# A change to a kernel

A Trainium2 kernel in raw Bass. Each change is traced through the code before it is run; then its result is given, and at the end why.

## The inputs

From the reference program:

~~~python
D_MODEL = 1024
BATCH = 1
SEQ = 1024
DEPTH = 2
N_MIXERS = 2
EPS = 1e-6
A_EXPAND = 2
A_WIDTH = A_EXPAND * D_MODEL
A_CHUNK = 128
A_HEADS = 16
A_HEAD_DIM = A_WIDTH // A_HEADS
B_GROUPS = ((128, 1), (512, 4), (2048, 16))
B_N_GROUPS = len(B_GROUPS)
B_HEADS = 16
B_HEAD_DIM = 64
B_WIDTH = B_HEADS * B_HEAD_DIM
B_QKV = B_N_GROUPS * 3 * B_WIDTH
B_TOTAL_HEADS = B_N_GROUPS * B_HEADS
REL_BUCKETS = 32
REL_EXACT = 8
REL_MAX_DISTANCE = 1024
N_A_LAYERS = (DEPTH + 1) // 2
N_B_LAYERS = DEPTH // 2
NEG_INF = -1e30
DEPTH_2 = 1
N_META = 16
CHUNK = 128
PAD = CHUNK - N_META
HEAD_DIM = 64
SB_HEADS = 4
SB_W = SB_HEADS * HEAD_DIM
SSD_HEADS = 8
SSD_W = SSD_HEADS * HEAD_DIM
SSD_GROUPS = 2
SSD_STATE = 128
SSD_CONV = 4
SSD_CONV_DIM = SSD_W + 2 * SSD_GROUPS * SSD_STATE
HG_HEADS = 4
HG_DK = 64
HG_DV = 64
HG_W = HG_HEADS * HG_DV
D_MIX = SB_W + SSD_W + HG_W
D_FF = 4 * D_MODEL
TINY = 1e-30
_first_inputs = second_inputs
_narrow_inputs = second_inputs
def setup_inputs(seed=0):
    out = dict(first_inputs(seed))
    for name, value in second_inputs(seed + 1).items():
        if name != "x":
            out[name + "_2"] = value
    return out
def setup_inputs(seed=0):
    import zlib
    import numpy as np
    out = dict(_drawn_inputs(seed))
    spreads = {}
    factors = {'ssd_D_2': 29.437}
    for name, (base, spread) in spreads.items():
        noise = np.random.default_rng([zlib.crc32(name.encode()), seed]).standard_normal(out[name].shape)
        drawn = base * np.exp(spread * noise) if base else spread * noise
        out[name] = jnp.asarray(drawn.astype(out[name].dtype))
    for name, factor in factors.items():
        out[name] = (out[name] * factor).astype(out[name].dtype)
    return out
~~~

## The kernel

This version passes the check below. Parts that the changes do not touch are left out, as marked.

~~~python
from contextlib import ExitStack
import numpy as np
import concourse.bass as bass
import concourse.mybir as mybir
F32 = mybir.dt.float32
F32R = mybir.dt.float32r
ACT = mybir.ActivationFunctionType
ALU = mybir.AluOpType
AX = mybir.AxisListType
P = 128
T = 1024
D = 1024
KT = D // P
EPS = 1e-6
HALF = 512
class Stage:
# ... lines 17 to 30 left out
    def sem(self, name):
        self.used.append(self.nc.alloc_semaphore(f"{self.name}_{name}"))
        return self.used[-1]
    def sems(self, name, n):
        return [self.sem(f"{name}{i}") for i in range(n)]
# ... lines 36 to 50 left out
        self.eng, self.sem, self.base, self.n = eng, sem, 0, 0
# ... lines 52 to 59 left out
class Stream:
    def __init__(self, st, buffers):
        self.nc, self.raw, self.hi, self.lo, self.uses, self.ran = st.nc, [], [], [], [], []
        self.loaded, self.hi_done, self.lo_done, self.multiplied = [], [], [], []
        for b in range(buffers):
            self.buffer(st, b)
    def buffer(self, st, b):
# ... lines 67 to 69 left out
        for sems, name in ((self.loaded, "loaded"), (self.hi_done, "hi_done"), (self.lo_done, "lo_done"), (self.multiplied, "multiplied")):
            sems.append(st.sem(f"w_{name}{b}"))
        self.uses.append(0)
        self.ran.append(0)
    def drop(self):
        for t in (self.raw, self.hi, self.lo, self.loaded, self.hi_done, self.lo_done, self.multiplied, self.uses, self.ran):
# ... lines 76 to 80 left out
    def left(self, eng, b, n):
        wait(eng, self.multiplied[b], self.ran[b] + n)
    def load(self, sp, b, n, src, dst=None):
# ... lines 84 to 86 left out
    def split_hi(self, act, b, n, free=None):
        act.wait_ge(self.loaded[b], 16 * (self.uses[b] + n) + 16)
        wait(act, *(free or (self.multiplied[b], self.ran[b] + n)))
# ... lines 90 to 106 left out
META = 16
U_SQ, U_SK = 8, 10
A_HEADS = 16
# ... lines 110 to 127 left out
        return tuple(st.sb(part, [P, KT, HALF], F32R) for part in ("hi", "lo"))
# ... lines 129 to 138 left out
class Pairs:
    BLOCKS = ("a11", "s2", "s3", "a12", "s1", "a22", "s4")
    N = 7
    def __init__(self, st, slots, raws, spare):
# ... lines 143 to 145 left out
        self.first_in, self.second_in = st.sems("p_first", 2), st.sems("p_second", 2)
        self.summed, self.hi_done, self.lo_done, self.multiplied = (st.sem(f"p_{n}") for n in ("summed", "hi_done", "lo_done", "multiplied"))
# ... lines 148 to 153 left out
    def load(self, sp, j, one, two):
        wait(sp, self.lo_done, self.N * (j - 1))
# ... lines 156 to 168 left out
        self.nc.vector.tensor_tensor(first[:, 0:HALF], first[:, 0:HALF], self.spare[:, :], ALU.add).then_inc(self.summed, 1)
    def add_four(self, dve, j):
        first, second = self.raws[j % 2]
        dve.wait_ge(self.summed, 4 * j + 3)
        self.nc.vector.tensor_tensor(first[:, HALF:], first[:, HALF:], first[:, 0:HALF], ALU.add).then_inc(self.summed, 1)
    def split_hi(self, act, j, i):
        n, name = self.N * j + i, self.BLOCKS[i]
        if name in ("a11", "a12"):
            act.wait_ge(self.first_in[j % 2], 16 * (j // 2) + 16)
        elif name == "a22":
            act.wait_ge(self.second_in[j % 2], 16 * (j // 2) + 16)
        else:
            act.wait_ge(self.summed, 4 * j + {"s1": 1, "s3": 2, "s2": 3, "s4": 4}[name])
        wait(act, self.multiplied, n - self.slots + 1)
        self.nc.scalar.activation(self.hi[n % self.slots][:, :], self.source(j, i), ACT.Copy).then_inc(self.hi_done, 1)
    def split_lo(self, dve, j, i):
        n = self.N * j + i
        dve.wait_ge(self.hi_done, n + 1)
        self.nc.vector.tensor_tensor(self.lo[n % self.slots][:, :], self.source(j, i), self.hi[n % self.slots][:, :].bitcast(F32),
                                     ALU.subtract).then_inc(self.lo_done, 1)
    def products(self, out, n, block, start, ks=range(KT // 2)):
        b = n % self.slots
        for k in ks:
            cols = slice(k * P, k * P + P)
            for m, (wp, ap) in enumerate(((self.hi, block[0]), (self.lo, block[0]), (self.hi, block[1]))):
                last = self.nc.tensor.matmul(out, wp[b][:, cols], ap[:, k, :], start=start and k == 0 and m == 0,
                                             stop=k == KT // 2 - 1 and m == 2, skip_group_check=True)
        return last
def gmlp(nc, a, w, hi, lo, x_kept, inv, vhat, y_dram, vecs, tiles, ident, ones, yo, norms, blocks, y_of, over_w):
    H = A_HEADS
    x = yo
    first_half, second_half = slice(0, HALF), slice(HALF, T)
    halves = (first_half, second_half)
    with Stage(nc, "ag") as st:
        with Stage(nc, "ae") as early:
            acc, squares = early.sb("acc", [P, T]), [early.sb(f"sq{b}", [P, T]) for b in range(2)]
        y_early = half_tiles(nc, "ye")
        blocks = dict(blocks)
        for name in ("b11", "t2"):
            blocks[name] = tuple(st.sb(f"{name}_{part}", [P, KT // 2, HALF], F32R) for part in ("hi", "lo"))
        with Stage(nc, "al") as late:
            blocks["b22"] = tuple(late.sb(f"b22_{part}", [P, KT // 2, HALF], F32R) for part in ("hi", "lo"))
            gu, tg, th, sv = (late.sb(n, [P, T]) for n in ("gu", "tg", "th", "sv"))
        with Stage(nc, "ao") as outs:
            sq = [outs.sb(f"sq{b}", [P, HALF]) for b in range(2)]
            scr = outs.sb("scr", [P, 3 * T])
            y_next = tuple(outs.sb(f"y_{part}", [P, KT, HALF], F32R) for part in ("hi", "lo"))
        vst = st.sb("vst", [P, 2, 4, KT, P])
        first, second, spare, v = over_w
        pairs = Pairs(st, 4, ((w.raw[0], w.raw[1]), (first, second)), spare)
        stats = st.sb("stats", [P, KT * 4, 6])
        n2, n3 = inv[:, first_half], inv[:, second_half]
        ws = ident
        bs = cbt = st.sb("bs", [P, P])
        gain = st.sb("gain", [P, KT])
        ln_g = st.sb("ln_g", [P, H])
        ln_b = st.sb("ln_b", [P, H])
        mv = st.sb("mv", [P, KT, 2])
        sd = st.sb("sd", [P, KT])
        rms_col = st.sb("rms_col", [P, KT])
        inv_col = st.sb("inv_col", [P, KT])
        rstd = st.sb("rstd", [P, KT])
        shift = st.sb("shift", [P, KT])
        eps = st.sb("eps", [P, 1])
        bank = [st.ps(f"bank{i}", [P, HALF]) for i in range(8)]
        bx, by, bz, bw = (b[:, :] for b in bank[0:4])
        z, sg, cs, total = bank[0:4], bank[4:6], bank[6], bank[7]
        s_x = st.sems("x_in", KT)
        s_norms = st.sem("norms_in")
        s_gain, s_eps, s_cst, s_lnp, s_hi, s_lo, s_sq, s_acc, s_tot, s_rms, s_icol, s_irow = (
            st.sem(n) for n in ("gain_in", "eps_s", "cst_in", "lnp_in", "hi_s", "lo_s", "sq_s", "acc_s", "tot_s", "rms_s", "icol_s", "irow_s"))
        s_bin_v, s_bmm, s_bv, s_bout, s_xin, s_ev, s_ysq, s_yacc, s_ytot, s_yln, s_inv = (
            st.sem(n) for n in ("bv_in", "bv_mm", "bv_s", "bv_out", "x_again", "y_out", "ysq_s", "yacc_s", "ytot_s", "yln_s", "inv_s"))
        s_vmm, s_gelu, s_bn, s_mv, s_sd, s_rstd, s_shift = (st.sem(n) for n in ("vmm", "gelu_s", "bn_s", "mv_s", "sd_s", "rstd_s", "shift_s"))
        s_vst = st.sems("v_stored", 2)
        s_vin, s_win, s_bin, s_vn, s_sg, s_cbt, s_th, s_th1, s_th2, s_s, s_y, s_yout = (
# ... lines 245 to 251 stand in the diff
        NV = len(v_units)
        v_pairs = NV // 2
        order, count = {}, 0
        for f, ms in passes:
            for m in ms:
                count += 1
                order[f, m] = count
        outs = [(h, c) for h in range(2) for c in range(KT)]
        NO = len(outs)
        n_all = v_pairs + NO
        quarter = {"b11": (slice(0, 4), first_half), "t2": (slice(0, 4), first_half), "t4": (slice(0, 4), first_half),
                   "t3": (slice(0, 4), second_half), "t1": (slice(0, 4), second_half),
                   "b21": (slice(4, 8), first_half), "b22": (slice(4, 8), second_half)}
        made_hi = ("b11", "t2", "b22", "t3", "b21", "t1", "t4")
        made_lo = ("b11", "t2", "b22", "t3", "t1", "b21", "t4")
        needs = {"t2": 4, "t3": 2, "t1": 6, "t4": 8}
        PRODUCTS = (("b11", bx, True), ("t2", by, True), ("t3", bz, True), ("b21", bx, False), ("t1", bw, True), ("t4", bz, False), ("b22", bw, False))
        def part_of(name, c):
            ks, cols = quarter[name]
            return x[:, ks.start + 2 * c:ks.start + 2 * c + 2, cols]
        def y_tiles(h, k):
            if h == 0:
                return (y_early, k) if k < KT else (y_of["mid"], k - KT)
            return (y_next, k) if k < KT else (y_early, k - KT)
        splits = [(0, k, 2) for k in range(0, H - 2, 2)] + [(0, H - 2, 1), (0, H - 1, 1)] + [(1, k, 2) for k in range(0, H, 2)]
        split_of = {(h, k + e): n for n, (h, k, ne) in enumerate(splits) for e in range(ne)}
        def y_split(n):
            h, k, ne = splits[n]
            tile, at = y_tiles(h, k)
            raw = y_of["raw"] if h == 0 else y_of["late"]
            return [t[:, at:at + ne, :] for t in tile], raw[:, k:k + ne, :]
        hot, far, table = scr[0:REL_BUCKETS, 0:BV], scr[0:B_HEADS, BV:2 * BV], scr[0:REL_BUCKETS, 2 * BV:2 * BV + 3 * B_HEADS]
        row = lambda t, j: bass.AP(t.tensor, j * P, [[0, P], [1, P]])
        @block.sync
        def _(sp):
            def load_v(u):
                f, ms, kp, pi = v_units[u]
                b, n = u % 2, u // 2
                w.load(sp, b, n, a["w_v"][4 * f:4 * f + 4, :, kp * 2 * P:(kp + 1) * 2 * P].rearrange("u p c -> p u c"),
                       w.raw[b][:, :].rearrange("p (u c) -> p u c", u=4))
            def load_x(k):
                sp.dma_start(x[:, k, :], a["x"][:, k, :]).then_inc(s_x[k], 16)
            def load_head(j):
                wait(sp, s_sg, j)
                sp.dma_start(v[:, :], vhat[j].rearrange("q m d -> q (m d)")).then_inc(s_vin, 16)
                sp.dma_start(ws[:, :], a["ws_t"][j]).then_inc(s_win, 16)
                wait(sp, s_s, 2 * j)
                sp.dma_start(bs[:, :], row(a["b_s"], j)).then_inc(s_bin, 16)
            def load_pair(j):
                u = 24 * (j // KT) + 2 * (j % KT)
                pairs.load(sp, j, a["w_ug"][u], a["w_ug"][u + 1])
            def load_out(b, n):
                w.load(sp, b, v_pairs + n, a["w_ug"][24 * b + 16 + outs[n][1]])
            sp.dma_start(gain[:, :], a["pre0"]).then_inc(s_gain, 16)
            load_x(0)
            load_v(0)
            load_x(1)
            load_v(1)
            for k in range(2, KT):
                load_x(k)
            sp.dma_start(ones, a["cst"][:, P:2 * P]).then_inc(s_cst, 16)
            sp.dma_start(ln_g[:, :], a["ln_g"].rearrange("(j p) -> p j", p=P), allow_slow_non_contiguous=True).then_inc(s_lnp, 16)
            sp.dma_start(ln_b[:, :], a["ln_b"].rearrange("(j p) -> p j", p=P), allow_slow_non_contiguous=True).then_inc(s_lnp, 16)
            for u in range(2, NV):
                load_v(u)
            for name, t in norms.items():
                sp.dma_start(t, a[name]).then_inc(s_norms, 16)
            for b in range(2):
                sp.wait_ge(w.lo_done[b], v_pairs)
            load_pair(0)
            for b in range(2):
                w.left(sp, b, v_pairs)
            sp.wait_ge(s_vst[0], 16)
            sp.wait_ge(s_vst[1], 16)
            load_head(0)
            load_pair(1)
# ... lines 328 to 336 stand in the diff
                        sp.wait_ge(s_vst[b], 32)
                if j == H - 1:
                    sp.wait_ge(pairs.lo_done, Pairs.N * (H - 1))
                    for b in range(2):
                        load_out(b, 0)
                if j:
                    load_head(j)
                    store_y(j - 1)
                if j + 2 < H:
                    load_pair(j + 2)
# ... lines 347 to 362 stand in the diff
            sp.wait_ge(s_norms, 16 * len(norms))
        @block.scalar
        def _(act):
            nc.scalar.preload_act_table_set(SQRT_SET)
            act.wait_ge(s_gain, 16)
            def part(k):
                act.wait_ge(s_x[k], 16)
                nc.scalar.activation(hi[:, k, :], x[:, k, :], ACT.Identity, scale=gain[:, k:k + 1]).then_inc(s_hi, 1)
            def square(k):
                wait(act, s_acc, max(1, k - 2) if k >= 2 else 0)
                nc.scalar.activation(squares[k % 2][:, :], x[:, k, :], ACT.Square).then_inc(s_sq, 1)
            def geluses(pi):
                f, ms = passes[pi]
                if f >= 2:
                    act.wait_ge(s_vst[f % 2], 16)
                    act.wait_ge(s_bn, 8 * (f - 1))
                for m in ms:
                    if m == ms[-1]:
                        w.left(act, 1, 2 * pi + 2)
                    else:
                        act.wait_ge(s_vmm, order[f, m] - pi)
                    nc.scalar.activation(vst[:, f % 2, :, m, :], bank[m][:, :].rearrange("p (j d) -> p j d", j=4),
                                         ACT.Gelu_apprx_tanh, scale=inv_col[:, m:m + 1]).then_inc(s_gelu, 1)
                if pi >= 1:
                    act.wait_ge(s_gelu, 8 * (f + 1))
                    act.dma_start(vhat[4 * f:4 * f + 4].rearrange("j q m d -> q j (m d)"),
                                  vst[:, f % 2, :, :, :].rearrange("p j m d -> p j (m d)")).then_inc(s_vst[f % 2], 16)
            def block_hi(name):
                for c in range(2):
                    act.wait_ge(*((s_sums, needs[name]) if name in needs else (s_xn, KT)))
                    if name == "b22":
                        act.wait_ge(s_vst[0], 32)
                        act.wait_ge(s_bn, 8 * 3)
                    nc.scalar.activation(blocks[name][0][:, 2 * c:2 * c + 2, :], part_of(name, c), ACT.Copy).then_inc(s_bhi, 1)
            w.split_hi(act, 0, 0)
            part(0)
            square(0)
            part(1)
            w.split_hi(act, 1, 0)
            square(1)
            for k in range(2, KT):
                part(k)
                if k == 5:
                    w.split_hi(act, 0, 1)
                square(k)
            w.split_hi(act, 1, 1)
            for u in range(3, NV):
                if u + 1 < NV:
                    w.split_hi(act, (u + 1) % 2, (u + 1) // 2)
                if u == 3:
                    act.wait_ge(s_eps, 1)
                    act.wait_ge(s_tot, 1)
                    nc.scalar.activation(rms_col[:, :], bank[4][:, 0:KT], ACT.Sqrt, bias=eps[:, :], scale=1.0 / D).then_inc(s_rms, 1)
                    act.wait_ge(s_tot, 2)
                    for h in range(2):
                        nc.scalar.activation(inv[:, halves[h]], bank[5 + h][:, :], ACT.Sqrt, bias=eps[:, :],
                                             scale=1.0 / D).then_inc(s_rms, 1)
                    nc.scalar.preload_act_table_set(GELU_SET)
                    act.wait_ge(s_icol, 1)
                if u == 13:
                    block_hi("b11")
                if u == 15:
                    block_hi("t2")
                if u == 17:
                    block_hi("b22")
                if u == NV - 1:
                    pairs.split_hi(act, 0, 0)
                    w.left(act, 0, v_pairs)
                    block_hi("t3")
                    pairs.split_hi(act, 0, 1)
                    pairs.split_hi(act, 0, 2)
                    block_hi("b21")
                    block_hi("t1")
                    pairs.split_hi(act, 0, 3)
                if u % 4 == 3:
                    geluses(v_units[u][3])
            def normalise(j):
                act.wait_ge(s_vin, 16 * j + 16)
                for m in range(KT):
                    last = nc.scalar.activation(v[:, m * P:m * P + P], v[:, m * P:m * P + P], ACT.Identity, bias=shift[:, m:m + 1],
                                                scale=rstd[:, m:m + 1])
                last.then_inc(s_vn, 1)
            def value(j):
                act.wait_ge(pairs.multiplied, Pairs.N * j + 4)
                wait(act, s_th2, j)
                if j == 0:
                    act.wait_ge(s_vst[1], 32)
                    act.wait_ge(s_bn, 8 * 4)
                nc.scalar.activation(gu[:, first_half], bx, ACT.Gelu_apprx_tanh).then_inc(s_c11, 1)
            def first_product(j):
                act.wait_ge(pairs.multiplied, Pairs.N * j + 1)
                wait(act, s_c12, j)
                nc.scalar.activation(n2, bx, ACT.Copy).then_inc(s_x11, 1)
            def value_late(j):
                act.wait_ge(s_c12, j + 1)
                nc.scalar.activation(gu[:, second_half], gu[:, second_half], ACT.Gelu_apprx_tanh).then_inc(s_gu, 1)
            def gate(j):
                act.wait_ge(s_c21, j + 1)
                wait(act, s_y, j)
                wait(act, s_yout, 16 * j)
                nc.scalar.activation(th[:, :], tg[:, :], ACT.Tanh, scale=-0.5).then_inc(s_th, 1)
            def y_upper(n):
                (y_hi, y_lo), raw = y_split(n)
                h, k, ne = splits[n]
                if h == 0:
# ... lines 468 to 474 stand in the diff
                        w.left(act, 0, v_pairs + KT)
                nc.scalar.activation(y_hi, raw, ACT.Copy).then_inc(s_yhi, 1)
            w.left(act, 1, v_pairs)
            block_hi("t4")
            first_product(0)
            for i in range(4, 7):
                pairs.split_hi(act, 0, i)
            value(0)
            nc.scalar.preload_act_table_set(SQRT_SET)
            act.wait_ge(s_mv, 1)
            nc.scalar.activation(sd[:, :], mv[:, :, 1:2].rearrange("p m a -> p (m a)"), ACT.Sqrt, bias=eps[:, :]).then_inc(s_sd, 1)
            nc.scalar.preload_act_table_set(GELU_SET)
            pairs.split_hi(act, 1, 0)
            act.wait_ge(s_shift, 1)
            normalise(0)
            for i in range(1, 3):
                pairs.split_hi(act, 1, i)
            for j in range(1, H):
                last = j == H - 1
                pairs.split_hi(act, j, 3)
                value_late(j - 1)
                first_product(j)
                pairs.split_hi(act, j, 4)
                gate(j - 1)
                pairs.split_hi(act, j, 5)
                normalise(j)
                pairs.split_hi(act, j, 6)
                if last:
                    for n in range(4):
                        y_upper(n)
                value(j)
                if not last:
                    for i in range(3):
                        pairs.split_hi(act, j + 1, i)
                else:
                    for n in range(4, 7):
                        y_upper(n)
                    act.wait_ge(pairs.lo_done, Pairs.N * H)
                    for b in range(2):
                        w.split_hi(act, b, v_pairs)
                    y_upper(7)
            value_late(H - 1)
            gate(H - 1)
            nc.scalar.preload_act_table_set(EXP_LN)
            y_upper(8)
            def inverse(h):
                act.wait_ge(s_ytot, h + 1)
                nc.scalar.activation(inv[:, halves[h]], total[:, :], ACT.Ln, bias=eps[:, :], scale=1.0 / D).then_inc(s_yln, 1)
                act.wait_ge(s_yln, h + 1)
                nc.scalar.activation(inv[:, halves[h]], inv[:, halves[h]], ACT.Exp, scale=-0.5).then_inc(s_inv, 1)
            for n, (h, c) in enumerate(outs):
                w.split_hi(act, 0, v_pairs + n + 1)
                if n in (3, 4, 5, 6):
                    y_upper(9 + n - 3)
                if n == KT - 1:
                    for i in range(4):
                        y_upper(13 + i)
                w.split_hi(act, 1, v_pairs + n + 1)
                if n == KT:
                    inverse(0)
                nc.scalar.activation(yo[:, c, halves[h]], z[n % 4][:, :], ACT.Copy).then_inc(s_ev, 1)
                if c >= 2:
                    act.wait_ge(s_yacc, (KT - 2) * h + c - 1)
                elif h:
                    act.wait_ge(s_ytot, h)
                nc.scalar.activation(sq[c % 2][:, :], z[n % 4][:, :], ACT.Square).then_inc(s_ysq, 1)
            inverse(1)
        @block.tensor
        def _(pe):
            for u, (f, ms, kp, pi) in enumerate(v_units):
                b, n = u % 2, u // 2
                w.upper(pe, b, n)
                wk = [t[b][:, :].rearrange("p (u k f) -> p k u f", u=4, k=2) for t in (w.hi, w.lo)]
                if u == 0:
                    pe.wait_ge(s_hi, 1)
                    for m in ms:
                        nc.tensor.matmul(bank[m][:, :], hi[:, 0, m * P:m * P + P], wk[0][:, 0], start=True, stop=False)
# ... lines 552 to 575 left out
                last.then_inc(w.multiplied[b], 1)
# ... lines 577 to 596 left out
            for j in range(H):
                for i, (name, out, start) in enumerate(PRODUCTS):
                    n = Pairs.N * j + i
# ... lines 600 to 620 left out
                    last.then_inc(pairs.multiplied, 1)
                    if i == 0 and j:
                        gating(j - 1)
            gating(H - 1)
            def out(n, b, ks):
                h, c = outs[n]
                for k in ks:
                    pe.wait_ge(s_ylo, split_of[h, k] + 1)
                    (y_hi, y_lo), at = y_tiles(h, k)
                    ws_ = slice((k % KT) * P, (k % KT + 1) * P)
                    for m, (wp, yp) in enumerate(((w.hi, y_hi), (w.lo, y_hi), (w.hi, y_lo))):
                        last = nc.tensor.matmul(z[n % 4][:, :], wp[b][:, ws_], yp[:, at, :], start=(k == 0 and m == 0), stop=(k == H - 1 and m == 2),
                                                skip_group_check=True)
                if ks[-1] in (KT - 1, H - 1):
                    last.then_inc(w.multiplied[b], 1)
# ... lines 636 to 640 left out
            lower, upper = tuple(range(KT)), tuple(range(KT, H))
            for n in range(NO):
                if n < 4:
                    pe.wait_ge((s_c11, s_n, s_c21, s_c12)[n], (H, 2 * H, H, H)[n])
# ... lines 645 to 652 left out
                if n == 3:
                    pe.wait_ge(s_bin_v, 48)
                    pe.wait_ge(s_s, 2 * H)
                    pe.wait_ge(s_cbt, H)
# ... lines 657 to 663 left out
        def _(dve):
# ... lines 665 to 750 left out
            def done(n):
                dve.wait_ge(pairs.multiplied, n)
# ... lines 753 to 762 left out
            def difference(j):
                done(Pairs.N * j + 2)
                dve.wait_ge(s_x11, j + 1)
                nc.vector.tensor_tensor(n2, n2, by, ALU.subtract).then_inc(s_n, 1)
            def last_value(j):
                done(Pairs.N * j + 7)
# ... lines 769 to 777 left out
            def result(j):
                dve.wait_ge(s_th2, j + 1)
                dve.wait_ge(s_s, 2 * j + 2)
                nc.vector.tensor_tensor(y_of["raw"][:, j, :], th[:, first_half], sv[:, first_half], ALU.mult)
                nc.vector.tensor_tensor(th[:, second_half], th[:, second_half], sv[:, second_half], ALU.mult).then_inc(s_y, 1)
            def y_lower(n):
                (y_hi, y_lo), raw = y_split(n)
                dve.wait_ge(s_yhi, n + 1)
                nc.vector.tensor_tensor(y_lo, raw, y_hi.bitcast(F32), ALU.subtract).then_inc(s_ylo, 1)
            def sum_of_three(j):
                done(Pairs.N * j + 3)
                dve.wait_ge(s_n, 2 * j + 1)
                nc.vector.tensor_tensor(n3, bz, n2, ALU.add).then_inc(s_n, 1)
            def gate_late(j):
                done(Pairs.N * j + 5)
                dve.wait_ge(s_n, 2 * j + 2)
                nc.vector.tensor_tensor(tg[:, second_half], bw, n3, ALU.add).then_inc(s_c22, 1)
            def gate_early(j):
                done(Pairs.N * j + 6)
# ... lines 797 to 810 left out
            dve.wait_ge(s_sd, 1)
            nc.vector.reciprocal(rstd[:, :], sd[:, :]).then_inc(s_rstd, 1)
            dve.wait_ge(s_rstd, 1)
            nc.vector.scalar_tensor_tensor(shift[:, :], mv[:, :, 0:1].rearrange("p m a -> p (m a)"), -1.0,
                                           rstd[:, :], ALU.mult, ALU.mult).then_inc(s_shift, 1)
            pairs.add_second(dve, 1)
            pairs.add_lower(dve, 1)
            pairs.split_lo(dve, 1, 0)
            gate_early(0)
            pairs.add_three(dve, 1)
            pairs.split_lo(dve, 1, 1)
            pairs.split_lo(dve, 1, 2)
            for j in range(1, H):
                last = j == H - 1
                last_value(j - 1)
                pairs.split_lo(dve, j, 3)
                pairs.add_four(dve, j)
                pairs.split_lo(dve, j, 4)
                gates(j - 1)
                difference(j)
                pairs.split_lo(dve, j, 5)
                swish(j - 1)
                sum_of_three(j)
                pairs.split_lo(dve, j, 6)
                if not last:
                    pairs.add_second(dve, j + 1)
                times_value(j - 1)
                if not last:
                    pairs.add_lower(dve, j + 1)
                    pairs.split_lo(dve, j + 1, 0)
                    pairs.add_three(dve, j + 1)
                else:
                    for n in range(4):
                        y_lower(n)
                gate_late(j)
                if not last:
                    pairs.split_lo(dve, j + 1, 1)
                result(j - 1)
                gate_early(j)
                if not last:
                    pairs.split_lo(dve, j + 1, 2)
            for n in range(4, 7):
                y_lower(n)
            w.split_lo(dve, 0, v_pairs)
            last_value(H - 1)
            dve.wait_ge(s_sg, H)
            w.split_lo(dve, 1, v_pairs)
            y_lower(7)
            gates(H - 1)
            swish(H - 1)
            times_value(H - 1)
            result(H - 1)
            y_lower(8)
            for n, (h, c) in enumerate(outs):
                w.left(dve, 0, v_pairs + n + 1)
                w.split_lo(dve, 0, v_pairs + n + 1)
                if n in (3, 4, 5, 6):
                    y_lower(9 + n - 3)
                if n == KT - 1:
                    for i in range(4):
                        y_lower(13 + i)
                if n == 4:
                    dve.wait_ge(s_bin_v, 48)
                    for gr in range(3):
                        dve.wait_ge(s_bmm, gr + 1)
                        cols = slice(gr * VEC, (gr + 1) * VEC)
                        nc.vector.scalar_tensor_tensor(far[:, cols], bank[4 + gr][0:B_HEADS, 0:VEC], -1.0, far[:, cols],
                                                       ALU.mult, ALU.add).then_inc(s_bv, 1)
                w.left(dve, 1, v_pairs + n + 1)
                w.split_lo(dve, 1, v_pairs + n + 1)
                if 0 < c < KT - 1:
                    dve.wait_ge(s_ysq, KT * h + c + 1)
                    if c == 1:
                        nc.vector.tensor_tensor(inv[:, halves[h]], sq[0][:, :], sq[1][:, :], ALU.add).then_inc(s_yacc, 1)
                    else:
                        dve.wait_ge(s_yacc, (KT - 2) * h + c - 1)
# ... lines 887 to 893 stand in the diff
            pool.wait_ge(s_bv, 3)
            for gr in range(3):
                pool.dma_start(vecs[gr * B_HEADS:(gr + 1) * B_HEADS, :], far[:, gr * VEC:(gr + 1) * VEC]).then_inc(s_bout, 16)
            pool.wait_ge(s_bout, 48)
            for gr in range(3):
                for h in range(0, B_HEADS, 4):
# ... lines 900 to 905 stand in the diff
    with Stage(nc, "at") as st:
        q = st.sb("q", [P, T])
        k_ = st.sb("k", [P, T + 2 * WINDOW])
        v = st.sb("v", [P, T // P + 1, P])
        bias = [[[st.sb(f"bias{g}{h}{x}", [P, BIAS_WIDTH[g]]) for x in range(BIAS_TILES[g])] for h in range(2)] for g in range(3)]
        logit = [st.sb(f"logit{b}", [P, 2, 256]) for b in range(2)]
        p = [st.sb(f"p{b}", [P, 2, 256]) for b in range(2)]
        return q, k_, v, bias, logit, p
def dilated_attention(nc, a_in, w, hi, lo, x_kept, yo, over_yo, inv, inv_post, x_out, bias_dram, o_dram, lse_dram, lead, lead_sum, ident, ones, post, pre):
    turns = 3 * B_PAIRS
    tiles = T // P
    SUB = 12
    with Stage(nc, "da") as st:
        nvar, width = BIAS_TILES, BIAS_WIDTH
        q, k_, v, bias, logit, p = over_yo
        q_new = st.sb("q_new", [P, T])
        k_new = st.sb("k_new", [P, T])
        v_new = st.sb("v_new", [P, T + 2 * WINDOW])
        pt = [st.sb("pt0", [P, 512])]
        y = x_again = over_same_bytes(nc, "da_y", [P, KT, T])
        m = [st.sb(f"m{b}", [P, T]) for b in range(2)]
        sq = [st.sb(f"sq{b}", [P, T]) for b in range(2)]
        acc = st.sb("acc", [P, T])
        st.sb("y_rest", [P, 3 * T])
        raws = over_same_bytes(nc, "da_raws", [P, 3, T])
        w.buffer(st, 2)
        pt.append(st.sb("pt1", [P, 512]))
        st.sb("spare", [P, 2 * KT])
        eps = st.sb("eps", [P, 1])
        nmax = st.sb("nmax", [P, tiles, B_HEADS])
        pad = st.sb("pad", [P, 1])
        pair_max = st.sb("pair_max", [P, tiles, 2])
        den = st.sb("den", [P, 3, tiles, B_HEADS])
        o = st.sb("o", [P, tiles, P])
        before = st.sb("before", [P, tiles, P])
        rden = st.sb("rden", [P, tiles, 2])
        lse_old = st.sb("lse_old", [P, tiles, B_HEADS])
        lse_new = st.sb("lse_new", [P, tiles, B_HEADS])
        lnd = st.sb("lnd", [P, tiles, 2])
        top = st.sb("top", [P, tiles, 2])
        both = st.sb("both", [P, 2, tiles, 2])
        share = st.sb("share", [P, 2, tiles, 2])
        wsum = st.sb("wsum", [P, tiles, 2])
        lns = st.sb("lns", [P, tiles, 2])
        rsum = st.sb("rsum", [P, tiles, 2])
        gain = st.sb("gain", [P, KT])
        post2 = st.sb("post2", [P, KT])
        meta = st.sb("meta", [P, KT, META])
        msq = st.sb("msq", [P, KT, META])
        th = [q_new, k_new]
        ym, xsq, xacc = [t[:, 0:HALF] for t in th], [t[:, HALF:] for t in th], pt[0]
        ysq = [v_new[:, b * HALF:(b + 1) * HALF] for b in range(2)]
        yacc = o[:, :, :].rearrange("p m c -> p (m c)")
        z = [st.ps(f"z{h}", [P, HALF]) for h in range(2)]
        qk = [st.ps(f"qk{b}", [P, HALF]) for b in range(2)]
        tr = [st.ps(f"tr{b}", [P, HALF]) for b in range(2)]
        pv = [st.ps(f"pv{b}", [P, HALF]) for b in range(2)]
        s_piece, s_new = st.sems("piece", 2), st.sem("new")
        (s_qs, s_vt, s_vts, s_qk, s_max, s_exp, s_t, s_pt, s_pv, s_rden, s_o, s_keep, s_bias, s_odma, s_zero, s_l, s_ldma) = (
            st.sem(x) for x in ("qs", "vt", "vts", "qk_s", "max", "exp", "t", "pt_s", "pv_s", "rden_s", "o_s", "keep", "bias_s", "odma", "zero", "l", "ldma"))
        s_free, s_ident, s_eps, s_m, s_xp, s_hi, s_lo, s_sq, s_acc, s_tot, s_ln, s_inv, s_kept = (
            st.sem(x) for x in ("gate_read", "ident_in", "eps_s", "m_s", "xp", "hi_s", "lo_s", "sq_s", "acc_s", "tot_s", "ln_s", "inv_s", "kept"))
        s_lnd, s_share, s_lns, s_merge, s_before, s_stored, s_turned, s_yt = (
            st.sem(x) for x in ("lnd_s", "share_s", "lns_s", "merge", "before_in", "stored", "turned", "yt"))
        s_raw, s_th, s_gate, s_lse, s_y, s_hi2, s_lo2 = (st.sem(x) for x in ("gate_raw", "th_s", "gate_s", "lse_s", "y_s", "hi2_s", "lo2_s"))
        s_ym, s_yx, s_yhi, s_xsq, s_xacc, s_xtot, s_xln = (st.sem(x) for x in ("ym", "yx", "yhi", "xsq", "xacc", "xtot", "xln"))
        s_x, s_meta, s_mg, s_mhi, s_msq, s_ev, s_ysq, s_yacc, s_ytot, s_yln, s_ydone = (
            st.sem(x) for x in ("x_again", "meta_in", "meta_s", "meta_hi", "meta_sq", "y_out", "ysq_s", "yacc_s", "ytot_s", "yln_s", "ydone"))
        block = st.block()
        first = (qk, tr, pv)
        units = range(3, 24)
        use = lambda j: (j % 2, turns + j // 2)
        done = lambda eng, j: eng.wait_ge(w.multiplied[j % 2], w.ran[j % 2] + (j - 1) // 2)
        unit = lambda j: a_in["w_bo"][j] if j < 16 else a_in["w_bo"][j - 8] if j < 24 else a_in["w_in2"][(U_SQ, U_SK)[j - 24]]
        out_of = lambda j: ((j - 8) // KT, (j - 8) % KT)
        halves = [slice(h * HALF, h * HALF + HALF) for h in range(2)]
        gate_bank, out_bank, tr_bank = (z, pv), (z[0], z[1], pv[0], pv[1]), (tr[0], tr[1], qk[0], qk[1])
# ... lines 983 to 1097 left out
        def _(act):
# ... lines 1099 to 1170 left out
            def next_upper(k):
                act.wait_ge(s_yx, k + 1)
                nc.scalar.activation(hi[:, k, halves[0]], yo[:, k, halves[0]], ACT.Identity, scale=gain[:, k:k + 1]).then_inc(s_yhi, 1)
# ... lines 1174 to 1182 left out
            def split(j):
                if j == 4:
                    w.split_hi(act, *use(j), free=(s_piece[1], 3 * turns + 3))
                else:
                    w.split_hi(act, *use(j), free=(w.multiplied[j % 2], w.ran[j % 2] + (j - 3) // 2))
# ... lines 1188 to 1231 left out
        def _(pe):
# ... lines 1233 to 1352 left out
            for j in units:
                b = j % 2
                w.split(pe, *use(j))
                if j < 8:
# ... lines 1357 to 1363 left out
                    last.then_inc(w.multiplied[b], 1)
                elif j == 8:
                    w.split(pe, *use(9))
                    for k in range(KT):
                        pe.wait_ge(s_lo2, k + 1)
                        for b in range(2):
                            last = w.products(out_bank[b][:, :], b, hi, lo, halves[0], (k,))
                            if k == KT - 1:
                                last.then_inc(w.multiplied[b], 1)
                elif j > 9:
# ... lines 1374 to 1376 left out
                    w.products(out_bank[j % 4][:, :], b, hi, lo, halves[out_of(j)[0]]).then_inc(w.multiplied[b], 1)
# ... lines 1378 to 1387 left out
        def _(dve):
            nc.vector.memset(eps[:, :], EPS).then_inc(s_eps, 1)
            def add(k):
                nc.vector.tensor_tensor(m[k % 2][:, :], yo[:, k, :], inv[:, :], ALU.mult).then_inc(s_m, 1)
                dve.wait_ge(s_m, k + 1)
                nc.vector.scalar_tensor_tensor(yo[:, k, :], m[k % 2][:, :], post[:, k:k + 1], x_kept[:, k, :],
# ... lines 1394 to 1587 left out
            def next_lower(k):
                dve.wait_ge(s_yx, k + 1)
                dve.wait_ge(s_yhi, k + 1)
# ... lines 1591 to 1643 left out
META = 16
LM = T + META
# ... lines 1646 to 1648 left out
SB_HEADS, HD = 4, 64
# ... lines 1650 to 1842 left out
def projection_and_sticks(nc, a, w, hi, lo, inv, x, x_again, x_out, over_x, heads, hg, keep, table, cst, proj, conv, o_cat, ident, ones):
# ... lines 1844 to 1856 left out
    NS = len(steps)
    N = NS * SB_HEADS
# ... lines 1859 to 1862 left out
    in_slot = lambda c: range(first_slot + rest * c // N, first_slot + rest * (c + 1) // N) if 0 <= c < N else ()
    tok = lambda kt: (0, META) if kt == 0 else (META + (kt - 1) * P, P)
    neg_tri, neg_ones, neg, blocks = (cst[n] for n in ("neg_suffix", "neg_ones", "not_before", "block64"))
    with Stage(nc, "pr") as st:
# ... lines 1867 to 1877 left out
        late, late_in = slice(META + HALF, LM), slice(HALF, T)
# ... lines 1879 to 1911 left out
        s_gone, s_rawout, s_scaled = st.sems("gone", 2), st.sems("raw_out", 3), st.sem("scaled")
# ... lines 1913 to 1921 left out
        def drive(eng, piece, slot, phase):
            for p in range(6, first_slot):
                piece(p)
            for c in range(-1, N):
                slot(c)
            for k in range(n_phases):
                if k < 6:
                    slot(N + k)
# ... lines 1930 to 1935 left out
        def _(sp):
# ... lines 1937 to 1964 left out
            def piece(p):
# ... lines 1966 to 1969 left out
                if j == 1:
# ... lines 1971 to 1974 left out
                    if u == HI:
                        sp.wait_ge(s_zout, 48)
                        sp.wait_ge(s_pv, N)
# ... lines 1978 to 2011 left out
        def _(pool):
            for k in range(KT):
                wait(pool, s_xp, k - 1)
                nc.gpsimd.tensor_tensor(m[k % 2], x[:, k, late_in], inv[:, late], ALU.mult).then_inc(s_m, 1)
# ... lines 2016 to 2025 left out
        def _(act):
            nc.scalar.preload_act_table_set(EXP_LN)
            act.wait_ge(s_norm, 32)
            for k in range(KT):
                act.wait_ge(s_xp, k + 1)
                nc.scalar.activation(hi[:, k, late], x[:, k, late_in], ACT.Identity, scale=pre[:, k:k + 1]).then_inc(s_hi, 1)
                if k >= 2:
                    act.wait_ge(s_acc0, max(1, k - 2))
                nc.scalar.activation(sq[k % 2], x[:, k, late_in], ACT.Square).then_inc(s_sq, 1)
            act.wait_ge(s_eps, 1)
            act.wait_ge(s_tot, 1)
            nc.scalar.activation(inv[:, late], pb[:, :], ACT.Ln, bias=eps[:, :], scale=1.0 / D).then_inc(s_ln, 1)
            act.wait_ge(s_ln, 1)
            nc.scalar.activation(inv[:, late], inv[:, late], ACT.Exp, scale=-0.5).then_inc(s_inv, 1)
# ... lines 2040 to 2085 left out
            def slot(c):
                if c + 1 < N:
# ... lines 2088 to 2097 left out
                if 0 <= c < N:
# ... lines 2099 to 2146 left out
        def _(pe):
# ... lines 2148 to 2159 left out
            nc.tensor.matmul(pb[:, :], ones, total[:, late], start=True, stop=True).then_inc(s_tot, 1)
# ... lines 2161 to 2211 left out
            def slot(c):
                if c + 1 < N:
# ... lines 2214 to 2227 left out
                if 0 <= c < N:
# ... lines 2229 to 2238 left out
                if 1 <= c <= N:
# ... lines 2240 to 2242 left out
            def phase(k):
                if k >= n_phases:
                    return
                if k == 0:
                    pe.wait_ge(s_w, N)
# ... lines 2248 to 2252 left out
        def _(dve):
# ... lines 2254 to 2258 left out
            def add(k):
                dve.wait_ge(s_m, k + 1)
                nc.vector.scalar_tensor_tensor(x[:, k, late_in], m[k % 2], post[:, k:k + 1], x_again[:, k, late_in],
                                               ALU.mult, ALU.add).then_inc(s_xp, 1)
            def lower(k):
                dve.wait_ge(s_xp, k + 1)
                dve.wait_ge(s_hi, k + 1)
                nc.vector.scalar_tensor_tensor(lo[:, k, late], x[:, k, late_in], pre[:, k:k + 1], hi[:, k, late].bitcast(F32),
                                               ALU.mult, ALU.subtract).then_inc(s_lo, 1)
            def gather(k):
                dve.wait_ge(s_sq, k + 1)
                t = total[:, late]
# ... lines 2271 to 2383 left out
            def slot(c):
                if 0 <= c < N:
# ... lines 2386 to 2395 left out
                if c + 1 < N:
# ... lines 2397 to 2493 left out
def gated_recurrence(nc, proj, gain, cst, keep, count, rows, x, x_in, o_cat, hg, one):
    NL = LEVELS + 1
    with Stage(nc, "hg") as st:
# ... lines 2497 to 2522 left out
        s_raw, s_x, s_v0 = st.sems("raw_s", 2), st.sem("x_in"), st.sem("v0_in")
# ... lines 2524 to 2944 left out
def output_and_mlp(nc, a, w, hi, lo, hi_f, lo_f, inv, x, proj, conv, o_cat, keep, cst, first, out):
    tiles, quarters, pairs = T // P, 4, KT // 2
# ... lines 2947 to 2959 left out
    with Stage(nc, "om") as st:
# ... lines 2961 to 2989 left out
        s_o = st.sems("o_in", tiles)
# ... lines 2991 to 3076 left out
        def _(pe):
# ... lines 3078 to 3087 left out
            for n, u in enumerate(units):
# ... lines 3089 to 3115 left out
                last.then_inc(w.multiplied[b], 1)
# ... lines 3117 to 3210 left out
def build(nc, a, out):
# ... lines 3212 to 3220 left out
    y_dram = nc.dram_tensor("y_rows", [A_HEADS, P, HALF], F32).ap()
    where = constants()[1]
    late = where["neg_suffix"][0]
    total = sum(n for _, n in where.values())
    with Stage(nc, "all") as top:
# ... lines 3226 to 3231 left out
        y_of = {"mid": half_tiles(nc, "ym")}
        hi = top.sb("hi", [P, KT, LM], F32R)
        x_kept = over_same_bytes(nc, "x_kept", [P, KT, LM])[:, :, META:]
        blocks.update(block_tiles(nc, "bb", ("t1", "t4")))
        y_of["late"] = over_same_bytes(nc, "y_late", [P, A_HEADS, HALF])
# ... lines 3237 to 3241 left out
        y_of["raw"] = over_same_bytes(nc, "y_raw", [P, A_HEADS, HALF])
# ... lines 3243 to 3246 left out
        gmlp(nc, a, w, hi_t, lo_t, x_kept, inv_t, vhat, y_dram, vecs, tiles, ident, ones, yo, norms, blocks, y_of, over_w)
        with Stage(nc, "mixers") as st:
            shapes = dict.fromkeys(("dt", "a", "cum", "ecum", "wend", "elast"), [P, NCH, SSD_HEADS])
            shapes.update(dsk=[P, SSD_HEADS], gn=[P, 2 * GH * HD], state=[P, 2, GH * HD], eps=[P, 1], hg_state=[P, 2, P], hg_gn=[P, 4 * HD])
            x_again = dilated_attention(nc, a, w, hi_t, lo_t, x_kept, yo, over_yo, inv_t, inv[:, META:], x_dram, tiles, o_dram, lse_dram, lead,
                                        lead_sum[:, :], ident, ones, norms["post0"], norms["pre1"])
            c = st.sb("cst", [P, total - late])
            cst = {name: c[:, at - late:at - late + n] for name, (at, n) in where.items() if at >= late}
            cst.update(ident=ident, ones=ones)
            keep = {name: st.sb(name, shape).ap() for name, shape in shapes.items()}
            with Stage(nc, "hp") as hp:
# ... lines 3258 to 3262 left out
                projection_and_sticks(nc, a, w, hi, lo, inv, x, x_again, x_dram, over_x, heads, hg, keep, (c[:, :], a["cst"][:, late:total]), cst, proj, conv,
                                      o_cat, ident, ones)
                gated_recurrence(nc, proj, a["hg_gain"], cst, keep, FIRST, hi_f, x, x_dram, o_cat, hg, ones)
            output_and_mlp(nc, a, w, hi_t, lo_t, hi_f, x_kept, inv_t, x, proj, conv, o_cat, keep, cst, FIRST, out)
# ... lines 3267 to 3325 left out
~~~

## The check

Each version is built for the chip and then run in the instruction-level simulator with its race detector on. The run must end, and the outputs must be finite and agree with the reference within bounds. A version can fail by a data race, a semaphore race, a deadlock, NaN or inf, wrong values, a read of memory that it has not written, or a refusal by the build. The simulator fills memory that was never written with NaN and refuses most reads of bytes that still belong to an earlier tile.

## Change 1, to the kernel above

~~~diff
--- before.py
+++ after.py
@@ -245,7 +245,8 @@
             st.sem(n) for n in ("v_in", "ws_in", "bs_in", "vn_s", "sg_s", "cbt_s", "th_s", "th1_s", "th2_s", "s_read", "y_s", "y_stored"))
         s_xn, s_sums, s_bhi, s_blo = (st.sem(n) for n in ("xn_s", "sums_s", "block_hi", "block_lo"))
         s_x11, s_n, s_c11, s_c12, s_c21, s_c22, s_gu = (st.sem(n) for n in ("x11_s", "n_s", "c11_s", "c12_s", "c21_s", "c22_s", "gu_s"))
-        s_late, s_yhi, s_ylo = (st.sem(n) for n in ("late_in", "yhi_s", "ylo_s"))
+        s_late = st.sems("late_in", 4)
+        s_yhi, s_ylo = (st.sem(n) for n in ("yhi_s", "ylo_s"))
         block = st.block()
         passes = [(0, (0, 1, 2, 3)), (0, (7, 4, 5, 6))] + [(f, tuple(range(KT))) for f in range(1, 4)]
         v_units = [(f, ms, kp, pi) for pi, (f, ms) in enumerate(passes) for kp in range(4)]
@@ -328,9 +329,6 @@
             def store_y(j):
                 sp.wait_ge(s_y, j + 1)
                 sp.dma_start(y_dram[j], th[:, second_half]).then_inc(s_yout, 16)
-            def load_y(g):
-                sp.wait_ge(s_yout, 16 * (4 * g + 4))
-                sp.dma_start(y_of["late"][:, 4 * g:4 * g + 4, :], y_dram[4 * g:4 * g + 4].rearrange("j p t -> p j t")).then_inc(s_late, 16)
             for j in range(H):
                 if j == 7:
                     for b in range(2):
@@ -347,16 +345,9 @@
             for b in range(2):
                 load_out(b, 1)
             store_y(H - 1)
-            sp.wait_ge(pairs.multiplied, Pairs.N * (H - 1) + 6)
             for n in range(2, NO):
                 for b in range(2):
                     load_out(b, n)
-                if n < 6:
-                    load_y(n - 2)
-                if n == KT + 1:
-                    sp.wait_ge(s_ylo, len(splits))
-                for k in range(0, 2) if n == KT + 1 else range(n - KT, n - KT + 1) if n > KT + 1 else ():
-                    sp.dma_start(x_kept[:, k, :], a["x"][:, k, :]).then_inc(s_xin, 16)
             for b in range(2):
                 w.load(sp, b, n_all, a["w_qkv"][b])
             sp.wait_ge(s_xin, 16 * KT)
@@ -468,7 +459,7 @@
                     act.wait_ge(s_y, k + ne)
                     act.wait_ge(pairs.multiplied, Pairs.N * (H - 1) + (2 if k < KT else 4))
                 else:
-                    act.wait_ge(s_late, 16 * (k // 4) + 16)
+                    act.wait_ge(s_late[k // 4], 16)
                     if k < KT:
                         act.wait_ge(pairs.multiplied, Pairs.N * H)
                     else:
@@ -887,7 +878,10 @@
                         nc.vector.tensor_tensor(inv[:, halves[h]], inv[:, halves[h]], sq[c % 2][:, :], ALU.add).then_inc(s_yacc, 1)
         @block.gpsimd
         def _(pool):
-            pool.wait_ge(s_yout, 16 * H)
+            pool.wait_ge(pairs.multiplied, Pairs.N * (H - 1) + 6)
+            for g in range(4):
+                pool.wait_ge(s_yout, 16 * (4 * g + 4))
+                pool.dma_start(y_of["late"][:, 4 * g:4 * g + 4, :], y_dram[4 * g:4 * g + 4].rearrange("j p t -> p j t")).then_inc(s_late[g], 16)
             pool.dma_start(hot, a["hot"]).then_inc(s_bin_v, 16)
             pool.dma_start(far, a["far"]).then_inc(s_bin_v, 16)
             pool.dma_start(table, a["rel_bias"]).then_inc(s_bin_v, 16)
@@ -900,6 +894,9 @@
                     pool.dma_start(tiles[gr * B_HEADS + h:gr * B_HEADS + h + 4, :, :],
                                    bass.AP(vecs.tensor, (gr * B_HEADS + h) * VEC + P - 1, [[VEC, 4], [-1, P], [1, 2 * P]])).then_inc(s_bout, 16)
             pool.wait_ge(s_bout, 48 + 16 * 12)
+            pool.wait_ge(s_ylo, len(splits))
+            for k in range(KT):
+                pool.dma_start(x_kept[:, k, :], a["x"][:, k, :]).then_inc(s_xin, 16)
     w.passed((n_all, n_all), (n_all, n_all))
 BIAS_TILES, BIAS_WIDTH = (3, 2, 1), (256, 256, 128)
 def attention_tiles(nc):
~~~

### Trace

1. The hunks, in order.
- H1: `s_late` becomes four semaphores; the stage holds three more.
- H2: `load_y` is removed, with its `sp.wait_ge(s_yout, 16 * (4 * g + 4))` and its DMA `y_dram` → `y_of["late"]`.
- H3: sync loses `sp.wait_ge(pairs.multiplied, Pairs.N * (H - 1) + 6)`, the `load_y` calls, `sp.wait_ge(s_ylo, len(splits))` and the eight `x_kept` loads on `s_xin`.
- H4: `y_upper` waits on `s_late[k // 4]` for 16.
- H5: pool replaces `pool.wait_ge(s_yout, 16 * H)` by the `pairs.multiplied` wait and four `s_yout`-gated loads into `y_of["late"]`.
- H6: pool ends with the `s_ylo` wait and the eight `x_kept` loads.

2. H1. `st.sems("late_in", 4)` makes `late_in0` to `late_in3`, names that collide with none printed. The Trainium skill, "Trainium Architecture — The Big Picture", gives 256 semaphores per core; some of these are reserved. The printed names of this stage come to about 70, plus 8 in `Pairs` and 8 in `w`, so three more fit.

3. H4. The `h == 1` splits are `(1, k, 2)` for k = 0, 2, ..., 14, at n = 9 to 16, so `len(splits)` = 7 + 2 + 8 = 17. k = 0 reads `late[:, 0:2]` after `s_late[0]`, k = 6 reads heads 6 and 7 after `s_late[1]`, k = 14 reads heads 14 and 15 after `s_late[3]`. Each pair lies in group k // 4. Each semaphore receives one DMA and is waited at the full 16. `y_lower(n)` reads the same bytes after `s_yhi` n + 1. These reads are ordered.

4. H5, operands. The shapes are those of `load_y`: destination [128, 4, 512], source rearranged `j p t -> p j t`, both F32 by the printed `y_dram` line and the use as `raw`. A plain DRAM to SBUF copy from GpSimd touches no PSUM and needs no transpose. It has 512 runs of 2 KiB per DMA.

5. H5, overwrite of the bytes under `y_of["late"]`. `build` declares it with `over_same_bytes` directly after the blocks `t1` and `t4`. In `PRODUCTS`, `t1` is index 4 and `t4` index 5, so the last head finishes them at `pairs.multiplied` = 7·15 + 6 = 111. Pool's first line waits for 111, the same value sync used. `hi` and `lo` were last read earlier in the value phase, and the `x_kept` reload is step 9. The overwrite is covered.

6. H5, the `s_yout` waits, which now come from another engine at another time. The increments come from `store_y(j)`: `sp.wait_ge(s_y, j + 1)`, then a DMA with `.then_inc(s_yout, 16)`. Are the stores serial? `gate(j)` waits `s_yout` 16·j before writing `th`, and `result(j)` comes after it through `s_th2`. So store j is issued only after stores 0 to j − 1 have landed, and the values 64, 128, 192, 256 each mean exactly 4, 8, 12, 16 finished stores. The data read is safe: group g reads `y_dram[4g:4g+4]` after those stores.

7. The same waits, against increments still to come. Pool reaches its loop at `pairs.multiplied` = 111. Where is `s_yout` then? In head j = 15 scalar runs `gate(14)`, which waits `s_yout` 224, before `pairs.split_hi(act, 15, 5)`. Product (15, 5) is number 7·15 + 5 + 1 = 111 and multiplies that slot. So `s_yout` ≥ 224 is already ordered before pool's loop, through scalar and tensor.
- g = 0, 1, 2: waits for 64, 128, 192 are met by stores already complete. Stores 14 and 15 may be in flight, but they lift the count from 224 upwards and cannot be what meets these waits.
- g = 3: the wait for 256 needs store 15, the last increment, the same value as the removed `16 * H`.
Scalar's own `wait(act, s_yout, 16 * j)` uses this semaphore at whole-store values too. No wait has two possible sets of increments.

8. The lines after the loop. `hot`, `far`, `table` are written into `scr` after the g = 3 wait for 256, so the removed `pool.wait_ge(s_yout, 16 * H)` is preserved in effect. Can pool's start close a cycle? 111 and 256 depend on the head loop and `store_y(H - 1)`, which wait on nothing printed from pool. The first use of a late load is `y_upper(9)` at n = 3, and `s_bin_v` 48 is waited by tensor at n = 3 and vector at n = 4. Pool issues all seven DMAs without needing those trips.

9. H6, overwrite. `x_kept` lies over the bytes of `hi`, as `y_of["late"]` does by the declaration order. The last reader of `late` is `y_lower(16)`, whose increment makes `s_ylo` = 17; the matching `y_upper(16)` precedes it through `s_yhi`. Pool waits for 17 before the first load. The four `late` DMAs finished earlier, since scalar waited on each `s_late[g]` before splits 9, 11, 13, 15. Tensor's reads of `t1` and `t4` were covered by pool's wait for 111. In the old order sync had also passed `load_out(b, 9)`; the body of `load` is left out. Do the out matmuls read these bytes? They read `y_early`, `y_next` and `y_of["mid"]`; `mid` is declared before `hi`, and `half_tiles` is left out. On the printed lines `x_kept` is declared after `hi`, so `mid` likely lies apart from the bytes that these loads write.

10. H6, progress and completion. `s_ylo` 17 is reached at vector trip n = 7, after `y_upper(13..16)`, which wait `w.left(act, 0, v_pairs + KT)`. That needs `load_out(0, 7)` from sync, which no longer waits on `s_ylo`, so no cycle forms. Pool first passes `s_bv` 3 (trip n = 4) and `s_bout` 48 + 192 = 240. The eight loads share `s_xin`, and the only printed wait is `sp.wait_ge(s_xin, 16 * KT)` = 128, the full count, so sync does not leave the block before they land. `x_kept[:, k, :]` is [128, 1024] at offset 16, F32 from an F32 input.

11. H3, the waits that left sync.
- The wait for 111 stood before `load_out(b, 2)`. That load writes `w.raw[b]`. Sync has already waited `pairs.lo_done` 105 at j = 15, and issued `load_out(b, 0)` and `load_out(b, 1)` into the same buffers without the 111 wait. `store_y(15)` waits `s_y` 16, which follows `last_value(15)` and `done(112)`, so 111 is implied anyway.
- The `s_ylo` wait stood after `load_out(b, 9)` and guarded `x_kept`. Later sync DMAs write only `w.raw[b]`, paced by `load`.
- The `s_yout` waits guarded `y_dram` reads; pool's wait for 256 still sees the last store complete inside the block.

12. Weighing. No step reached a failure. The riskiest new access is the `x_kept` load from pool over the bytes of `y_of["late"]`, closed by `pool.wait_ge(s_ylo, len(splits))`. Next comes the `late` load over `t1` and `t4`, closed by the wait for 111. The remaining doubt is a semaphore complaint on the early `s_yout` waits, which step 7 found unambiguous. The version should pass.

Verdict before the run: it passes the check (chance of passing: 82 in 100).

### Result

The version passed the check. It also gave the right result on a Trainium2 chip.

## Why change 1 passed

A near version failed with a semaphore race:

~~~text
SemaphoreRace: Activation (I-1284) waits for semaphore $180 ag_late_in >= 16, which can be met by Pool (I-6351) (incremented it to 16) and also by Pool (I-6357) (incremented it to 64): on hardware the wait may pass after either.
~~~

From that version to this one:

~~~diff
--- before.py
+++ after.py
@@ -246,5 +246,6 @@
         s_xn, s_sums, s_bhi, s_blo = (st.sem(n) for n in ("xn_s", "sums_s", "block_hi", "block_lo"))
         s_x11, s_n, s_c11, s_c12, s_c21, s_c22, s_gu = (st.sem(n) for n in ("x11_s", "n_s", "c11_s", "c12_s", "c21_s", "c22_s", "gu_s"))
-        s_late, s_yhi, s_ylo = (st.sem(n) for n in ("late_in", "yhi_s", "ylo_s"))
+        s_late = st.sems("late_in", 4)
+        s_yhi, s_ylo = (st.sem(n) for n in ("yhi_s", "ylo_s"))
         block = st.block()
         passes = [(0, (0, 1, 2, 3)), (0, (7, 4, 5, 6))] + [(f, tuple(range(KT))) for f in range(1, 4)]
@@ -459,5 +460,5 @@
                     act.wait_ge(pairs.multiplied, Pairs.N * (H - 1) + (2 if k < KT else 4))
                 else:
-                    act.wait_ge(s_late, 16 * (k // 4) + 16)
+                    act.wait_ge(s_late[k // 4], 16)
                     if k < KT:
                         act.wait_ge(pairs.multiplied, Pairs.N * H)
@@ -881,5 +882,5 @@
             for g in range(4):
                 pool.wait_ge(s_yout, 16 * (4 * g + 4))
-                pool.dma_start(y_of["late"][:, 4 * g:4 * g + 4, :], y_dram[4 * g:4 * g + 4].rearrange("j p t -> p j t")).then_inc(s_late, 16)
+                pool.dma_start(y_of["late"][:, 4 * g:4 * g + 4, :], y_dram[4 * g:4 * g + 4].rearrange("j p t -> p j t")).then_inc(s_late[g], 16)
             pool.dma_start(hot, a["hot"]).then_inc(s_bin_v, 16)
             pool.dma_start(far, a["far"]).then_inc(s_bin_v, 16)
~~~

The weak spot was the four loads into `y_of["late"]` once they moved to pool. Pool enters its loop at `pairs.multiplied` 111, when `s_yout` is already at least 224, so the waits for 64, 128 and 192 pass at once. Three loads go out back to back, and the fourth follows at 256 without waiting for them.

The Trainium skill, "DMA: Bandwidth & Descriptors", states the deciding rule: DMAs in flight on one semaphore fill each other's count, so each needs its own when a wait counts only some of them. `s_late = st.sems("late_in", 4)`, `.then_inc(s_late[g], 16)` and `act.wait_ge(s_late[k // 4], 16)` give each wait exactly one DMA.

The near version kept one `s_late`. Its message shows Activation's wait for `ag_late_in >= 16`, which is `16 * (k // 4) + 16` for k below 4, met by I-6351 (to 16) or I-6357 (to 64), likely the loads g = 0 and g = 3. Message and page agree.

The kernel before the change also shared `s_late`. There each `load_y` stood behind a trip of `load_out` on the same sync queue, which likely kept the waits on `s_late` unambiguous; the body of `load` is left out.

The trace in hindsight. Step 3 decided it: one DMA per `s_late[g]`, each waited at the full 16. Step 7 showed the first three `s_yout` waits already met at 111, but did not link that to overlapping loads; the doubt left in step 12 was about `s_yout`, not `s_late`.

Step 9's claim that `x_kept` and `y_of["late"]` lie over the bytes of `hi` runs against the printed code. `build` passes `x_kept` to `output_and_mlp` as `lo_f`, beside `hi_f`. In `dilated_attention`, `over_same_bytes` for `da_y` has the size of the tiles declared after it (`m`, `sq`, `acc`, `y_rest`), not of one declared before. The ordering of the `x_kept` loads by `s_ylo` does not depend on that claim.

The run settles the `s_yout` doubt for the race detector. Steps 5 and 9 inferred which bytes `y_of["late"]`, `x_kept` and `y_of["mid"]` share from declaration order, with `over_same_bytes` and `half_tiles` left out. Step 11 rested on the left-out `load`; its chain from `s_y` 16 to 112 is printed, in the first line of `last_value` and the order of vector's calls. Step 2's semaphore total was an estimate. The pass raised none of these.

To carry over. When DMAs that share a counting semaphore move to another queue, check whether the waits before them are already met, so that several are in flight together. If so, a wait below the full total, whose counted increments are not already ordered before it, is ambiguous when an increment it does not count is ordered neither after the wait nor after the increments it counts; such an order, a semaphore of its own for each DMA waited at 16, or a wait for the full total then cures it.
